# Ordering of the first sixteen weight and input splits on the scalar and vector engines: manual scheduling replaced by issue-after chains

A Trainium2 kernel in Tile, reviewed for correctness before it was run.

## The reference

~~~python
import math
import jax, jax.numpy as jnp
from jax import lax
import numpy as np
D_MODEL = 2048
BATCH = 1
SEQ = 256
DEPTH = 1
HEAD_DIM = 128
N_HEADS = D_MODEL // HEAD_DIM
N_KV_HEADS = 4
ROPE_DIM = HEAD_DIM // 4
ROPE_THETA = 500000.0
N_IDX_HEADS = 16
IDX_DIM = 64
IDX_ROPE_DIM = IDX_DIM // 4
TOPK_MAX = 256
Q_BLOCK = 128
D_RNN = (4 * D_MODEL // 3) // 256 * 256
LRU_BLOCKS = 16
LRU_BLOCK = D_RNN // LRU_BLOCKS
CONV_WIDTH = 4
LRU_C = 8.0
D_FF = (8 * D_MODEL // 3 + 255) // 256 * 256
LN_EPS = 1e-5
DN_ALPHA = (2.0 * DEPTH) ** 0.25
DN_BETA = (8.0 * DEPTH) ** -0.25
IN_WIDTHS = (N_HEADS * HEAD_DIM, N_KV_HEADS * HEAD_DIM, N_KV_HEADS * HEAD_DIM,
             N_IDX_HEADS * IDX_DIM, IDX_DIM, N_IDX_HEADS, D_RNN, D_RNN, 2 * D_MODEL)
IN_TOTAL = sum(IN_WIDTHS)
kernel_name = "hybrid_dsa_rglru_macaron_deepnorm"
def layer_norm(x, g, b):
    xf = x.astype(jnp.float32)
    mu = jnp.mean(xf, axis=-1, keepdims=True)
    var = jnp.mean(jnp.square(xf - mu), axis=-1, keepdims=True)
    y = (xf - mu) * lax.rsqrt(var + LN_EPS) * g.astype(jnp.float32) + b.astype(jnp.float32)
    return y.astype(x.dtype)
def swiglu(h, w_in, w_out):
    a, b = jnp.split(h @ w_in, 2, axis=-1)
    return (jax.nn.silu(a) * b) @ w_out
def rope(t, positions, rot_dim):
    half = rot_dim // 2
    inv_freq = jnp.power(ROPE_THETA, -(jnp.arange(half, dtype=jnp.float32) * 2.0 / rot_dim))
    ang = positions.astype(jnp.float32)[..., None] * inv_freq
    cos = jnp.cos(ang)[:, :, None, :].astype(t.dtype)
    sin = jnp.sin(ang)[:, :, None, :].astype(t.dtype)
    t1 = t[..., :half]
    t2 = t[..., half:rot_dim]
    return jnp.concatenate([t1 * cos - t2 * sin, t2 * cos + t1 * sin, t[..., rot_dim:]], axis=-1)
def split_cols(p):
    offs = []
    acc = 0
    for w in IN_WIDTHS[:-1]:
        acc += w
        offs.append(acc)
    return jnp.split(p, offs, axis=-1)
def dsa_attention(q, k, v, qi, ki, wi):
    B, S = q.shape[0], q.shape[1]
    topk = min(TOPK_MAX, S // 4)
    nb = S // Q_BLOCK
    G = N_HEADS // N_KV_HEADS
    qg = q.reshape(B, S, N_KV_HEADS, G, HEAD_DIM)
    key_pos = jnp.arange(S)
    scale = HEAD_DIM ** -0.5
    gather = jax.vmap(lambda t, i: t[i])
    def blocks(a):
        return a.reshape((B, nb, Q_BLOCK) + a.shape[2:]).swapaxes(0, 1)
    def one_block(args):
        start, qb, qib, wib = args
        qpos = start + jnp.arange(Q_BLOCK)
        causal = key_pos[None, :] <= qpos[:, None]
        logits = jnp.einsum('bqhd,bsd->bqhs', qib, ki).astype(jnp.float32)
        score = jnp.einsum('bqhs,bqh->bqs', jax.nn.relu(logits), wib.astype(jnp.float32))
        score = jnp.where(causal[None], score, -jnp.inf)
        _, idx = lax.top_k(score, topk)
        valid = idx <= qpos[None, :, None]
        k_sel = gather(k, idx)
        v_sel = gather(v, idx)
        s = jnp.einsum('bqhgd,bqkhd->bqhgk', qb, k_sel).astype(jnp.float32) * scale
        s = jnp.where(valid[:, :, None, None, :], s, -jnp.inf)
        p = jax.nn.softmax(s, axis=-1).astype(v.dtype)
        o = jnp.einsum('bqhgk,bqkhd->bqhgd', p, v_sel)
        return o.reshape(B, Q_BLOCK, N_HEADS * HEAD_DIM)
    starts = jnp.arange(nb) * Q_BLOCK
    out = lax.map(one_block, (starts, blocks(qg), blocks(qi), blocks(wi)))
    return out.swapaxes(0, 1).reshape(B, S, N_HEADS * HEAD_DIM)
def rglru_branch(rx, rg, conv_w, conv_b, wa, ba, wx, bx, lam):
    B, S = rx.shape[0], rx.shape[1]
    xc = lax.conv_general_dilated(
        rx, conv_w[:, None, :], window_strides=(1,), padding=[(CONV_WIDTH - 1, 0)],
        dimension_numbers=('NWC', 'WIO', 'NWC'), feature_group_count=D_RNN) + conv_b
    xb = xc.reshape(B, S, LRU_BLOCKS, LRU_BLOCK)
    r = jax.nn.sigmoid(jnp.einsum('btnc,ncd->btnd', xb, wa).reshape(B, S, D_RNN) + ba)
    i = jax.nn.sigmoid(jnp.einsum('btnc,ncd->btnd', xb, wx).reshape(B, S, D_RNN) + bx)
    log_a = -LRU_C * r.astype(jnp.float32) * jax.nn.softplus(-lam.astype(jnp.float32))
    a = jnp.exp(log_a)
    b = jnp.sqrt(-jnp.expm1(2.0 * log_a)) * (i * xc).astype(jnp.float32)
    def combine(left, right):
        a1, b1 = left
        a2, b2 = right
        return a1 * a2, a2 * b1 + b2
    _, hseq = lax.associative_scan(combine, (a, b), axis=1)
    return hseq.astype(rx.dtype) * jax.nn.gelu(rg)
def setup_inputs(seed: int = 0) -> dict:
    key = jax.random.key(seed)
    ks = jax.random.split(key, 24)
    f32 = jnp.float32
    L = DEPTH
    def nrm(k, shape, fan_in, mult=1.0):
        return jax.random.normal(k, shape, f32) * (fan_in ** -0.5) * mult
    def gain(k):
        return 1.0 + 0.02 * jax.random.normal(k, (L, D_MODEL), f32)
    def bias(k, n):
        return 0.02 * jax.random.normal(k, (L, n), f32)
    u = jax.random.uniform(ks[13], (L, D_RNN), f32, minval=0.9, maxval=0.999)
    s = u ** (1.0 / LRU_C)
    lru_lambda = jnp.log(s) - jnp.log1p(-s)
    return {
        "x": jax.random.normal(ks[0], (BATCH, SEQ, D_MODEL), f32),
        "positions": jnp.tile(jnp.arange(SEQ, dtype=jnp.int32)[None, :], (BATCH, 1)),
        "ffn1_w_in": nrm(ks[1], (L, D_MODEL, 2 * D_FF), D_MODEL),
        "ffn1_w_out": nrm(ks[2], (L, D_FF, D_MODEL), D_FF, DN_BETA),
        "ln1_g": gain(ks[3]),
        "ln1_b": bias(ks[4], D_MODEL),
        "w_in": nrm(ks[5], (L, D_MODEL, IN_TOTAL), D_MODEL),
        "conv_w": nrm(ks[6], (L, CONV_WIDTH, D_RNN), CONV_WIDTH),
        "conv_b": bias(ks[7], D_RNN),
        "lru_wa": nrm(ks[8], (L, LRU_BLOCKS, LRU_BLOCK, LRU_BLOCK), LRU_BLOCK),
        "lru_ba": bias(ks[9], D_RNN),
        "lru_wx": nrm(ks[10], (L, LRU_BLOCKS, LRU_BLOCK, LRU_BLOCK), LRU_BLOCK),
        "lru_bx": bias(ks[11], D_RNN),
        "lru_lambda": lru_lambda,
        "w_attn_branch": nrm(ks[12], (L, N_HEADS * HEAD_DIM, D_MODEL), N_HEADS * HEAD_DIM),
        "w_rnn_branch": nrm(ks[14], (L, D_RNN, D_MODEL), D_RNN),
        "w_out": nrm(ks[15], (L, D_MODEL, D_MODEL), D_MODEL, DN_BETA),
        "ln2_g": gain(ks[16]),
        "ln2_b": bias(ks[17], D_MODEL),
        "ffn2_w_in": nrm(ks[18], (L, D_MODEL, 2 * D_FF), D_MODEL),
        "ffn2_w_out": nrm(ks[19], (L, D_FF, D_MODEL), D_FF, DN_BETA),
        "ln3_g": gain(ks[20]),
        "ln3_b": bias(ks[21], D_MODEL),
    }
def reference(x, positions, ffn1_w_in, ffn1_w_out, ln1_g, ln1_b, w_in, conv_w, conv_b,
              lru_wa, lru_ba, lru_wx, lru_bx, lru_lambda, w_attn_branch, w_rnn_branch, w_out,
              ln2_g, ln2_b, ffn2_w_in, ffn2_w_out, ln3_g, ln3_b):
    B, S, _ = x.shape
    h = x
    for l in range(DEPTH):
        h = layer_norm(DN_ALPHA * h + 0.5 * swiglu(h, ffn1_w_in[l], ffn1_w_out[l]), ln1_g[l], ln1_b[l])
        q, k, v, qi, ki, wi, rx, rg, gates = split_cols(h @ w_in[l])
        q = rope(q.reshape(B, S, N_HEADS, HEAD_DIM), positions, ROPE_DIM)
        k = rope(k.reshape(B, S, N_KV_HEADS, HEAD_DIM), positions, ROPE_DIM)
        v = v.reshape(B, S, N_KV_HEADS, HEAD_DIM)
        qi = rope(qi.reshape(B, S, N_IDX_HEADS, IDX_DIM), positions, IDX_ROPE_DIM)
        ki = rope(ki.reshape(B, S, 1, IDX_DIM), positions, IDX_ROPE_DIM)[:, :, 0, :]
        wi = wi * (N_IDX_HEADS ** -0.5 * IDX_DIM ** -0.5)
        y_attn = dsa_attention(q, k, v, qi, ki, wi)
        y_rnn = rglru_branch(rx, rg, conv_w[l], conv_b[l], lru_wa[l], lru_ba[l],
                             lru_wx[l], lru_bx[l], lru_lambda[l])
        g_attn, g_rnn = jnp.split(jax.nn.sigmoid(gates), 2, axis=-1)
        merged = g_attn * (y_attn @ w_attn_branch[l]) + g_rnn * (y_rnn @ w_rnn_branch[l])
        h = layer_norm(DN_ALPHA * h + merged @ w_out[l], ln2_g[l], ln2_b[l])
        h = layer_norm(DN_ALPHA * h + 0.5 * swiglu(h, ffn2_w_in[l], ffn2_w_out[l]), ln3_g[l], ln3_b[l])
    return h
_drawn_inputs = setup_inputs
def setup_inputs(seed=0):
    import zlib
    import numpy as np
    out = dict(_drawn_inputs(seed))
    spreads = {}
    factors = {'ln1_g': 2.724,
     'conv_b': 4.052,
     'lru_ba': 45.345,
     'lru_bx': 34.224,
     'ln2_g': 2.877,
     'ln2_b': 2.797,
     'ln3_g': 8.268,
     'ln3_b': 7.957}
    for name, (base, spread) in spreads.items():
        noise = np.random.default_rng([zlib.crc32(name.encode()), seed]).standard_normal(out[name].shape)
        drawn = base * np.exp(spread * noise) if base else spread * noise
        out[name] = __import__('jax').numpy.asarray(drawn.astype(out[name].dtype))
    for name, factor in factors.items():
        out[name] = (out[name] * factor).astype(out[name].dtype)
    return out
~~~

## The kernel before

This version passed the check below.

Parts that the change does not touch are left out, as marked.

~~~python
from collections import deque
from contextlib import ExitStack, nullcontext
import concourse.bass as bass
import concourse.tile as tile
from concourse import mybir
from concourse._compat import with_exitstack
F32 = mybir.dt.float32
F32R = mybir.dt.float32r
I32 = mybir.dt.int32
AF = mybir.ActivationFunctionType
OP = mybir.AluOpType
AX = mybir.AxisListType.X
P = 128
S = 256
D = 2048
FF = 5632
NK = D // P
NKF = FF // P
NBK = NKF // 2
SEGS = ((0, 2), (2, 6), (6, 10), (10, 14), (14, 18), (18, 22))
NH = 16
NKV = 4
NIH = 16
RNN = 2560
NR = RNN // P
EPS = 1e-5 / 2.0 ** 0.5
ALPHA = 2.0 ** 0.25
HALF = 0.5 / ALPHA
THETA = 500000.0
TOPK = 64
NEG = -1e30
TAKEN = -3e38
ATT_SCALE = 128.0 ** -0.5
WI_SCALE = 16.0 ** -0.5 * 64.0 ** -0.5
LRU_C = 8.0
GRP = 4
TPG = NR // GRP
COLS = {}
_n = 0
for _k, _w in (("ln1_g", NK), ("ln1_b", NK), ("ln2_g", NK), ("ln2_b", NK), ("conv_w", 4 * NR),
               ("conv_b", NR), ("ba", NR), ("bx", NR), ("lam", NR)):
    COLS[_k] = (_n, _w)
    _n += _w
NCOLS = _n
LAG = 2
U_BUFS = 53
Z_BUFS = 1
T_BUFS = 8
RAW_BUFS = 5
RAWF_BUFS = 3
WS_BUFS = 1
HL_BUFS = 5
AHEAD = 4
LOADS = 6
FORMS = ("p1q3", "p2", "q5p7", "q4p6")
PIECE = 1024
THREE = (1, 2, 3)
BANKS = {"c": (0, 1), "p1q3": (2, 0), "p2": (0,), "q5p7": (3,), "q4p6": (1, 2)}
FAST_A = (2, 3)
ONE_A = (3,)
def block_plan(chunks, fills, lead=2, n=4, late=True):
    plain = [("c", k) for q in range(n) if q not in chunks for k in (4 * q, 4 * q + 2)]
    forms = [(f, q) for q in chunks for f in FORMS]
    rest = ["o"] * fills
# ... lines 65 to 67 left out
    while plain or rest:
        for which in (plain, rest) if late else (rest, plain):
            if which:
                p = which.pop(0)
                slow.append((p, 0) if p == "o" else p)
    if not forms:
        return plan + slow
    step = len(forms) / (len(slow) + 1)
# ... lines 76 to 87 left out
FILLS = [(g, nb, 2 * p) for g, (b0, b1) in enumerate(SEGS[:-1]) for nb in range(4) for p in range(b1 - b0)]
PLANS = layer_plans()
PLANS2 = layer_plans()
A_ORDER = (6, 7, None, 4, 5, 0, 1, 2, 3)
A_FAST = {b: () if b == 6 else ONE_A if b in (5, 1) else FAST_A for b in range(8)}
GATE_FAST = ((), (), (), (3,), FAST_A, FAST_A, (), ())
YA_FAST = ((), (0, 1), (0, 1), (0, 1))
YR_FAST = ((0, 1), (0, 1), (0,), (0,))
MG_FAST = ((), (0, 1), (0,))
YA_FORMS = (0, 1)
YR_FORMS = (0, 1)
MG_FORMS = (0, 1)
LAG_MG = (7, 3)
assert all(sum(f == "o" for p in q for f, _ in p) == len(FILLS) for q in (PLANS, PLANS2))
OUT_LAST = ([(nb, k) for nb in (0, 1) for k in (0, 2, 4)] + [(nb, 6) for nb in (0, 1)]
            + [(nb, k) for nb in (2, 3) for k in (0, 2, 4, 6)])
PAIR = [(n, k) for k in range(0, 12, 2) for n in range(2)] + [(n, k) for n in range(2) for k in (12, 14)]
assert PLANS[0] == PLANS[1] == block_plan((), 0)
LAG_PAIR = 4
LAG_T = (7, 6)
LAG_LN = 4
WIDE = (4, 3, 2)
WARM = 10
LAG_ROPE = 5
def pairs(w):
    return w.rearrange("p (h q) -> p q h", h=2)
class Weights:
    def __init__(self, nc, pool, pieces, on_piece, on_load, on_split):
        self.nc, self.pool, self.on_piece, self.on_load, self.on_split = nc, pool, on_piece, on_load, on_split
        self.fast_pool = None
        self.wide = None
# ... lines 119 to 123 left out
        self.loaded = 0
        self.split = 0
        self.cur = -1
        self.limit = None
# ... lines 128 to 131 left out
    def size(self, i):
        ap, form = self.pieces[i]
        return ap.shape[1] if not form else 512 if form == "p2" else PIECE
    def load_to(self, i):
        nc = self.nc
        while self.loaded <= min(i, len(self.pieces) - 1):
            ap, form = self.pieces[self.loaded]
            k = self.key(self.loaded)
            if k not in self.raw:
                n = ap.shape[1]
                if form:
                    t = self.fast_pool.tile([P, 2 * PIECE], F32, name=f"rf{self.loaded}", tag="rf", bufs=RAWF_BUFS)
                else:
                    t = self.pool.tile([P, PIECE], F32, name=f"raw{self.loaded}", tag="raw", bufs=RAW_BUFS)
                self.raw[k] = t
                self.on_load(self.loaded)
                if self.loaded:
                    nc.sync.dma_start(t[:, :n], ap)
                else:
                    nc.sync.dma_start(t[:, :n // 2], ap[:, :n // 2])
                    nc.sync.dma_start(t[:, n // 2:n], ap[:, n // 2:])
            self.loaded += 1
    def prefetch(self, n):
        nc = self.nc
        done = self.loaded
        for i in range(self.loaded, len(self.pieces)):
            ap, form = self.pieces[i]
            if form and self.key(i) not in self.raw:
                self.loaded, n = i, n - 1
                self.load_to(i)
                if not n:
                    break
        self.loaded = done
    def operand(self, k, form):
        v = self.nc.vector
        b = self.raw[k].rearrange("p (r j c) -> p j r c", r=4, j=4)
        if form == "p1q3":
            t = self.fast_pool.tile([P, PIECE], F32, name=f"ws{self.split}", tag="ws", bufs=WS_BUFS)
            t = self.sums[k] = t.rearrange("p (f r c) -> p f r c", f=2, r=4)
            v.tensor_tensor(t, b[:, 0:4:3], b[:, 1:2].to_broadcast([P, 2, 4, P]), op=OP.add)
            return b[:, 0:4:3]
        t = self.sums[k]
        if form == "p2":
            v.tensor_tensor(b[:, 1], t[:, 1], b[:, 0], op=OP.add)
            return b[:, 2:3]
        if form == "q5p7":
            v.tensor_tensor(b[:, 0], b[:, 1], b[:, 2], op=OP.add)
            return t
        del self.sums[k]
        return b[:, 0:2]
    def split_to(self, i, step=PIECE):
        nc = self.nc
        while self.split <= min(i, len(self.pieces) - 1):
            form = self.pieces[self.split][1]
            self.load_to(self.split)
            with self.pinned() if self.split < NK else nullcontext():
                self.on_split(self.split)
            k = self.key(self.split)
            if self.split in self.wides:
                h, l = ([self.wide() for _ in range(2)] for _ in range(2))
                for c in range(2):
                    src = self.raw[k][:, c * 512:(c + 1) * 512]
                    nc.scalar.activation(h[c], src, AF.Copy)
                    nc.vector.tensor_tensor(l[c], src, h[c], op=OP.subtract)
                self.hl[self.split] = (h, l)
                del self.raw[k]
                self.split += 1
                continue
            h, l = (self.pool.tile([P, PIECE], F32R, name=f"w{s}{self.split}", tag=f"w{s}", bufs=HL_BUFS)
                    for s in "hl")
            n = self.size(self.split)
            if form:
                parts = [(self.operand(k, form), *(x[:, :n].rearrange("p (f r c) -> p f r c", r=4, c=P)
                                                   for x in (h, l)))]
            else:
                parts = [tuple(x[:, q:min(n, q + step)] for x in (self.raw[k], h, l)) for q in range(0, n, step)]
            with self.pinned() if self.split < NK else nullcontext():
                for src, hp, lp in parts:
                    self.last_h = nc.scalar.activation(hp, src, AF.Copy)
                    self.last = nc.vector.tensor_tensor(lp, src, hp, op=OP.subtract)
            self.hl[self.split] = (h, l)
            if form in (None, FORMS[-1]):
                del self.raw[k]
            self.split += 1
    def unit(self, n):
        if self.cur < 0 or self.off == self.size(self.cur):
            self.hl.pop(self.cur, None)
            self.cur += 1
            self.off = 0
            self.load_to(self.cur + AHEAD + LOADS)
            self.split_to(self.limit or self.cur + AHEAD)
            self.on_piece()
        h, l = self.hl[self.cur]
        o = self.off
        self.off += n
        assert self.off <= self.size(self.cur)
        if self.cur in self.wides:
            return pairs(h[o // 512]), pairs(l[o // 512])
        if n == P:
            return h[:, o:o + n], l[:, o:o + n]
        if n == 512:
            return pairs(h[:, o:o + n]), pairs(l[:, o:o + n])
        f, r = divmod(o // S, 2)
        return tuple(v[:, f * 512:(f + 1) * 512].rearrange("p (h r c) -> p r c h", h=2, r=2)[:, r] for v in (h, l))
class Background:
    def __init__(self):
        self.lanes = {}
    def add(self, lane, gen, width=1):
        self.lanes.setdefault(lane, [deque(), [], width])[0].append(gen)
    def step(self):
        for lane in list(self.lanes):
            queue, active, width = self.lanes[lane]
            for g in list(active):
                if next(g, StopIteration) is StopIteration:
                    active.remove(g)
            if len(active) < width and queue:
                g = queue.popleft()
                if next(g, StopIteration) is not StopIteration:
                    active.append(g)
    def busy(self, lane):
        return lane in self.lanes and bool(self.lanes[lane][0] or self.lanes[lane][1])
    def drain(self, *lanes):
        while any(self.busy(l) for l in lanes):
# ... lines 255 to 269 left out
def tile_layer(ctx, tc, x_fm, x_tm, pos, f1a, f1o, wA, wki, wB, wG, lru, wab, wrb, wo, f2a, f2o,
               cols_d, ln1_g, ln1_b, ln2_g, ln2_b, ln3_g, ln3_b, out):
    nc = tc.nc
    pool = ctx.enter_context(tc.tile_pool(name="sb", bufs=1))
    spill = ctx.enter_context(tc.tile_pool(name="dr", bufs=1, space=bass.MemoryType.DRAM))
    psum = ctx.enter_context(tc.tile_pool(name="ps", bufs=1, space=bass.MemoryType.PSUM))
    ctx.enter_context(tc.manual_schedule(engines={mybir.EngineType.PE, mybir.EngineType.SP, mybir.EngineType.Pool}))
    V, A, T, G = nc.vector, nc.scalar, nc.tensor, nc.gpsimd
    count = [0]
# ... lines 279 to 281 left out
    def U(s="u", dt=F32):
        return pool.tile([P, 512], dt, name=name(s), tag="u", bufs=U_BUFS)
    def UHL(s):
        return U(s, F32R).rearrange("p (a t) -> p a t", a=2)
    def T1(s="t"):
        return temps.tile([P, S], F32, name=name(s), tag="t", bufs=T_BUFS)
    def SM(n, s="s", dt=F32):
        return pool.tile([P, 32], dt, name=name(s), tag="sm", bufs=21)[:, :n]
    def C(shape, s, dt=F32):
        return pool.tile(shape, dt, name=s)
    def MM():
        return psum.tile([P, 512], F32, name=name("mm"), tag="mm", bufs=4)
    def BP():
        return psum.tile([P, 512], F32, name=name("bp"), tag="bp", bufs=4)
# ... lines 296 to 301 left out
    def block_pieces(ap, plan, fills=None, fo=None):
        chunk = {}
        for f, k in plan:
# ... lines 305 to 310 left out
            else:
                if k not in chunk:
                    chunk[k] = ap[:, k * 2048:(k + 1) * 2048]
                pieces.append((chunk[k], f))
    def ffn_pieces(fa, fo, plans, pair=False):
        fills = iter(FILLS)
        if pair:
            plain([fa[n][:, k * 512:k * 512 + PIECE] for n, k in PAIR])
        for n, plan in enumerate(plans):
            if n > 1 or not pair:
                block_pieces(fa[n], plan, fills, fo)
        for nb, k in OUT_LAST:
            k += 2 * SEGS[-1][0]
            plain([fo[nb][:, k * 512:k * 512 + PIECE]])
    wides = set()
    def wide(n):
        wides.update(range(len(pieces) - n, len(pieces)))
    ffn_pieces(f1a, f1o, PLANS, True)
    wide(WIDE[0])
    for i, b in enumerate(A_ORDER):
        if b is None:
            plain([wki])
        elif i == 0:
            plain([wA[b]])
        else:
            block_pieces(wA[b], block_plan(A_FAST[b], 0, 0))
    RX, RG = 0, NR
    for b in range(6):
        block_pieces(wG[b], block_plan(GATE_FAST[b], 0, 0))
    for b in range(4):
        block_pieces(wab[b], block_plan(YA_FAST[b], 0, 0))
    for i in range(NR + LAG):
        if i < NR:
            plain([wB[RX + i], wB[RG + i]])
        if i >= LAG:
            g, c = divmod(i - LAG, TPG)
            plain([lru[g][:, 2 * P * c:2 * P * (c + 1)]])
            if c == TPG - 1:
                plain([lru[g][:, 2 * P * TPG:]])
    for b in range(6, 8):
        block_pieces(wG[b], block_plan(GATE_FAST[b], 0, 0))
    for b in range(4):
        block_pieces(wrb[b], block_plan(YR_FAST[b], 0, 0, NR // 4))
    for nb in range(3):
        block_pieces(wo[nb], block_plan(MG_FAST[nb], 0, 0))
    plain([wo[3]])
    wide(WIDE[1])
    ffn_pieces(f2a, f2o, PLANS2)
    wide(WIDE[2])
    W = Weights(nc, pool, pieces, bg.step, lambda i: load_x_fm(i // 2) if i < NK and i % 2 == 0 else None,
                lambda i: xs.extend(split_x(i // 2)) if i < NK and i % 2 == 0 else None)
    W.wide = lambda: U("wd", F32R)
    W.pinned = tc.manual_schedule
    W.wides = wides
    W.fast_pool = ctx.enter_context(tc.tile_pool(name="f1", bufs=1))
    temps = ctx.enter_context(tc.tile_pool(name="t", bufs=1))
    xraw = [U("x") for _ in range(NK // 2)]
    def warm_up():
        raw, t = U("wu"), U("wu", F32R)
        V.memset(raw, 1.0)
        V.tensor_copy(t, raw)
        for _ in range(WARM):
            ps = BP()
            T.matmul(ps, t[:, :P], t, start=True, stop=True)
    warm_up()
    def load_x_fm(k2):
        nc.sync.dma_start(xraw[k2], x_fm[:, k2 * 512:(k2 + 1) * 512])
    def split_x(k2):
        r = []
        for c in range(2):
            src = xraw[k2][:, c * S:(c + 1) * S]
            hl = UHL("xs")
            A.activation(hl[:, 0], src, AF.Copy)
            V.tensor_tensor(hl[:, 1], src, hl[:, 0], op=OP.subtract)
            r.append(hl)
        return r
    xs = []
    W.load_to(4)
    cols = C([P, NCOLS], "cols")
    G.dma_start(cols, cols_d)
    posi = C([P, 2], "posi", I32)
    G.dma_start(posi, pos)
    tri = C([P, P], "tri")
    jp = tri.bitcast(I32)
    G.iota(jp, pattern=[[1, P]], base=0, channel_multiplier=-1)
    invf = C([P, 16], "invf")
    for i in range(16):
        G.memset(invf[:, i:i + 1], float(THETA ** (-(2.0 * i) / 32)))
    mhalf = C([P, 1], "mhalf")
    G.memset(mhalf, -0.5)
    def col(k, i):
        o, w = COLS[k]
        return cols[:, o + i:o + i + 1]
    ident = C([P, P], "ident")
    cs = C([P, 2, 16], "cs")
    sn = C([P, 2, 16], "sn")
    hba = C([P, NR], "hba")
    hbx = C([P, NR], "hbx")
    sp2 = C([P, NR], "sp2")
    sm2 = C([P, NR], "sm2")
    C([P, 8], "gap")
    def first_consts():
        V.tensor_scalar(ident, jp, 0.0, None, op0=OP.is_equal)
        yield
    def consts():
        V.tensor_scalar(tri, jp, 0.0, NEG, op0=OP.is_gt, op1=OP.mult)
        posf = SM(2)
        V.tensor_copy(posf, posi)
        yield
        ang = SM(32)
        for t in range(2):
            V.tensor_scalar(ang[:, t * 16:t * 16 + 16], invf, posf[:, t:t + 1], None, op0=OP.mult)
        yield
        for dst, turn, shift in ((sn, 0.0, 0.0), (cs, 0.25, 1.5707963267948966)):
            k = SM(32)
            r = SM(32)
            V.tensor_scalar(k, ang, 0.15915494309189535, turn, op0=OP.mult, op1=OP.add)
            V.tensor_scalar(k, k, 12582912.0, None, op0=OP.add)
            V.tensor_scalar(k, k, 12582912.0, None, op0=OP.subtract)
            V.scalar_tensor_tensor(r, k, -6.28125, ang, op0=OP.mult, op1=OP.add)
            V.scalar_tensor_tensor(r, k, -0.0019350051879882812, r, op0=OP.mult, op1=OP.add)
# ... lines 432 to 437 left out
    def recurrent_consts():
# ... lines 439 to 453 left out
        V.tensor_scalar(n, ya, 1.4426950408889634, 12582912.0, op0=OP.mult, op1=OP.add)
        V.tensor_scalar(n, n, 12582912.0, None, op0=OP.subtract)
        yield
        r = SM(NR)
        V.scalar_tensor_tensor(r, n, 0.693359375, ya, op0=OP.mult, op1=OP.subtract)
        V.scalar_tensor_tensor(r, n, -0.00021219444005469057, r, op0=OP.mult, op1=OP.add)
        e = SM(NR)
# ... lines 461 to 491 left out
    for i in range(4):
        W.split_to(i, (256, 512, PIECE, PIECE)[i])
    def later(gen, ins):
        while True:
            with tc.issue_after(ins):
                if next(gen, StopIteration) is StopIteration:
                    return
            yield
    def left(src, forms, k):
        s = U("sf")
        a = [v.rearrange("p (t c) -> p t c", t=2) for v in src]
        q = s.rearrange("p (f c) -> p f c", f=4)
        V.tensor_tensor(q[:, 0], a[0][:, 1], a[1][:, 1], op=OP.subtract)
        V.tensor_tensor(q[:, 2], a[0][:, 0], a[0][:, 1], op=OP.subtract)
        V.tensor_tensor(q[:, 1], q[:, 0], a[0][:, 0], op=OP.subtract)
        V.tensor_tensor(q[:, 3], a[1][:, 0], q[:, 1], op=OP.add)
        h, l = U("sh", F32R), U("sl", F32R)
        A.activation(h, s, AF.Copy)
        V.tensor_tensor(l, s, h, op=OP.subtract)
        forms[k] = h, l
    def left_x(forms):
        for _ in range(8):
            yield
        for q in THREE:
            for k in (2 * q, 2 * q + 1):
                left((xraw[k][:, :S], xraw[k][:, S:]), forms, k)
                yield
    def left_later(src, forms, k):
        yield
        left(src, forms, k)
    def left_again(x, forms, chunks, lag=0):
        for _ in range(lag):
            yield
        for k in (2 * q + r for q in chunks for r in range(2)):
            f = [T1(), T1()]
            for c in range(2):
                V.tensor_tensor(f[c], x[2 * k + c][:, 0], x[2 * k + c][:, 1], op=OP.add)
            if not lag:
                yield
            left(f, forms, k)
            yield
    xf = {}
    bg.add("main", later(first_consts(), W.last.ins))
    bg.add("main", later(left_x(xf), W.last.ins))
    bg.add("main", later(consts(), W.last.ins))
    Y = [[None] * 4 for _ in range(2)]
    def load_x():
# ... lines 539 to 563 left out
    def residual_away(g, b):
        def wide():
            return W.fast_pool.tile([P, D], F32, name=name("ry"), tag="rf", bufs=RAWF_BUFS)
# ... lines 567 to 577 left out
        for nb in range(4):
            for v in ys:
                with tc.issue_after(W.last.ins):
                    V.tensor_tensor(part(v, nb), part(v, nb), part(gr, nb), op=OP.mult)
                yield
# ... lines 583 to 589 left out
    def back():
        for nb in range(4):
# ... lines 592 to 594 left out
            yield
    def mmB(ps, x, w, first, last):
        T.matmul(ps, w[0], x.rearrange("p a t -> p (a t)"), start=first, stop=False)
        T.matmul(ps[:, :S], w[1], x[:, 0], start=False, stop=last)
    def blockB(x):
        ps = BP()
# ... lines 601 to 634 left out
    def blockF(x, forms, plan, fill):
        c = e = None
        first, last = {}, {}
        for i, (f, k) in enumerate(plan):
            for b in BANKS.get(f, ()):
                first.setdefault(b, i)
                last[b] = i
        skip = 0
        if getattr(x, "halves", None):
# ... lines 644 to 646 left out
        for i, (form, k) in enumerate(plan):
            if i < skip:
                continue
            if form == "o":
                fill()
                continue
            if not c:
                c = [MM(), MM()]
            start, stop = ([f.get(b) == i for b in range(4)] for f in (first, last))
            if form == "c":
                together([(c[t], *halves_of(x[j], t), w, start[t] and j == k, stop[t] and j > k)
                          for j, w in ((j, W.unit(512)) for j in (k, k + 1)) for t in range(2)])
                continue
            if not e:
                e = [BP(), BP()]
            c11, c12, c21 = c[0][:, :S], c[0][:, S:], c[1][:, :S]
# ... lines 663 to 679 left out
    def first_pair(x, done):
        ps = [[MM(), MM()] for _ in range(2)]
        for n, k in PAIR:
            together([(ps[n][t], *halves_of(x[j], t), w, j == 0, j == NK - 1)
                      for j, w in ((j, W.unit(512)) for j in (k, k + 1)) for t in range(2)])
            if k == NK - 2:
                done(n, ps[n])
    def blockA(x, finish=None, lag=0, ln=None):
# ... lines 688 to 711 left out
    def sumB(ps):
        t = T1()
        A.activation(t, ps[:, S:], AF.Copy)
        s = T1()
        V.tensor_tensor(s, ps[:, :S], t, op=OP.add)
        return s
    def split(dst, f):
        A.activation(dst[:, 0], f, AF.Copy)
        V.tensor_tensor(dst[:, 1], f, dst[:, 0], op=OP.subtract)
    stats = {}
    def new_stats(widths=(24, 24)):
# ... lines 723 to 727 left out
    class Norm:
        last = False
        def chain(self, t):
            if t == 0:
# ... lines 732 to 734 left out
            V.tensor_scalar(ve, mv[:, 1:2], EPS, None, op0=OP.add)
            if self.last and t == 1:
                A.activation(r, ve, AF.Sqrt)
                V.reciprocal(r, r)
# ... lines 739 to 742 left out
    class InnerNorm(Norm):
        def __init__(self, gk, bk, fast, after):
            self.gk, self.bk, self.fast, self.after = gk, bk, fast, after
            self.hs = Lazy(NK, 4, self.block, 1, 2)
            self.forms = {}
            self.hs.halves = self
        def half(self, t):
            with tc.high_priority():
                self.emit(t)
        def emit(self, t):
# ... lines 753 to 756 left out
            for nb in range(2):
# ... lines 758 to 761 left out
                for j in range(4):
# ... lines 763 to 765 left out
                    h, l = (self.first[k][:, i, t * P:(t + 1) * P] for i in range(2))
                    src = ps[:, j * P:(j + 1) * P]
                    self.scaled(f, src, k, t == 1 and j % 2)
                    A.activation(h, f, AF.Copy)
                    V.tensor_tensor(l, f, h, op=OP.subtract)
                if t == 1 and self.f[nb]:
                    for c2, f in enumerate(self.f[nb]):
# ... lines 773 to 776 left out
        def norm(self, nb, t):
            y = Y[t][nb]
            V.tensor_scalar(y, y, self.mv[t], self.r[t], op0=OP.subtract, op1=OP.mult)
        def scaled(self, f, src, k, by_v):
            if by_v:
                V.tensor_scalar(f, src, col(self.gk, k), col(self.bk, k), op0=OP.mult, op1=OP.add)
            else:
                A.activation(f, src, AF.Identity, scale=col(self.gk, k), bias=col(self.bk, k))
        def out(self, k, hl, f, src):
            self.scaled(f, src, k, k % 2)
            split(hl, f)
        def block(self, nb):
            for t in range(2):
                self.norm(nb, t)
            hs = []
            for c2 in range(2):
# ... lines 793 to 799 left out
                for c in range(2):
                    hl = UHL("hs")
                    f = fs[:, c * S:(c + 1) * S] if fast else T1()
                    with tc.high_priority():
                        self.out(nb * 4 + c2 * 2 + c, hl, f, ps[:, c * S:(c + 1) * S])
                    hs.append(hl)
# ... lines 806 to 810 left out
    class OuterNorm(Norm):
        last = True
        def __init__(self, g, b):
            self.g, self.b, self.rows = g, b, []
        def load(self):
            for v in (self.g, self.b):
                t = W.fast_pool.tile([P, D], F32, name=name("row"), tag="rf", bufs=RAWF_BUFS)
# ... lines 818 to 822 left out
        def finish(self):
            with tc.high_priority():
                self.chain(1)
            sums = {}
# ... lines 827 to 829 left out
            def first(t, nb):
                y = Y[t][nb]
                V.scalar_tensor_tensor(y, y, self.mv[t], self.rows[0][nb], op0=OP.subtract, op1=OP.mult)
            def second(t, nb, o=0, w=512):
                y = Y[t][nb][:, o:o + w]
# ... lines 835 to 842 left out
            diag = U("dg")[:, :P]
            A.activation(diag, ident, AF.Copy, scale=self.r[1])
            def by_pe(nb, o=0, w=512):
                ps, y = sums[nb, o], Y[1][nb][:, o:o + w]
                T.matmul(ps, diag, y, start=False, stop=True)
                A.activation(y, ps, AF.Copy)
            first(1, 0)
            first(1, 2)
# ... lines 851 to 860 left out
    def last_blocks(x, done):
        n = len(x)
        def stats_of(*a):
            with tc.high_priority():
                done(*a)
        c = MM(), MM()
# ... lines 867 to 883 left out
        for h in range(2):
# ... lines 885 to 887 left out
            y = Y[1][3][:, o:o + S]
            with tc.high_priority():
                V.scalar_tensor_tensor(y, d[1 + h][:, :S], HALF, y, op0=OP.mult, op1=OP.add)
                V.bn_stats(stats["st"][1][:, 18 + 6 * h:24 + 6 * h], y)
    def out_product(x, ln, forms=None, pair=False):
# ... lines 893 to 896 left out
        def end(ps, t):
            with tc.high_priority():
                done(3, ps, t)
        if not pair:
            ready = ()
        else:
            ready = [[MM(), MM()] for _ in range(2)]
            for nb, k0 in OUT_LAST[:8]:
                together([(ready[nb][t], *halves_of(x[k], t), w, k == 0, k == len(x) - 1)
                          for k, w in ((k, W.unit(512)) for k in (k0, k0 + 1)) for t in range(2)])
                if k0 == 6:
                    for t in range(2):
                        done(nb, ready[nb], t)
                    if nb == 1 and ln.last:
                        ln.load()
                    elif nb == 1:
                        W.prefetch(2)
        if ln.last:
            last_blocks(x, done)
            ln.finish()
            return
        for nb in range(len(ready), 4):
# ... lines 919 to 921 left out
            else:
                ps, e = blockF(x, forms, block_plan(MG_FAST[nb] if forms is not None else (), 0, 0, len(x) // 4), None)
                if e:
                    ps = joined(ps, e)
                for t in range(2):
                    done(nb, ps, t)
    def ffn(x, forms, ln, plans):
        def gate(c, e, g, i, lag, plain):
            z = W.fast_pool.tile([P, 4 * S], F32, name=name("z"), tag="z", bufs=Z_BUFS)
            z4 = z.rearrange("p (j c) -> p j c", j=4)
            a, b = z4[:, 0:4:2], z4[:, 1:4:2]
            if e:
                p1, p6, p7, q5 = e[0][:, :S], e[0][:, S:], e[1][:, :S], e[1][:, S:]
                A.activation(z4[:, 0], p1, AF.Copy)
                V.tensor_tensor(z4[:, 1], z4[:, 0], p6, op=OP.add)
                V.tensor_tensor(z4[:, 2], z4[:, 1], p7, op=OP.add)
                V.tensor_tensor(b, q5[:, None, :].to_broadcast([P, 2, S]), z4[:, 1:3], op=OP.subtract)
                for t in range(2):
                    w = 512 if plain or t == 0 else S
# ... lines 941 to 943 left out
            else:
                for t in range(2):
                    A.activation(z4[:, 2 * t], c[t][:, :S], AF.Silu)
                    A.activation(z4[:, 2 * t + 1], c[t][:, S:], AF.Copy)
            V.tensor_tensor(a, a, b, op=OP.mult)
            for _ in range(lag):
# ... lines 950 to 954 left out
            for k in range(2):
                hl = UHL("g")
                with tc.high_priority() if g is first else nullcontext():
                    split(hl, ps[:, k * S:(k + 1) * S])
                g[i + k] = hl
        g = [[None] * (2 * (b1 - b0)) for b0, b1 in SEGS]
# ... lines 961 to 963 left out
        def fill():
# ... lines 965 to 969 left out
            if k0 + 2 == len(g[s]):
                for t in range(2):
                    u = W.fast_pool.tile([P, 512], F32, name=name("yd"), tag="yd", bufs=2)
                    A.activation(u, open_ps[t], AF.Copy, scale=HALF)
                    G.dma_start(Y[t][nb], u, accum_op=OP.add)
        def begin(n, c):
            task = gate(c, None, g[0], 2 * n, LAG_PAIR + n, True)
            with tc.high_priority():
                next(task)
            bg.add("gate", task)
        if not ln.last:
            first_pair(x, begin)
        for s, (b0, b1) in enumerate(SEGS):
            for n in range(b0, b1):
                if n < 2 and not ln.last:
                    continue
                if 2 < n < 6:
                    MM(), MM()
                c, e = blockF(x, forms, plans[n], fill)
                task = gate(c, e, g[s], 2 * (n - b0), LAG_T[n == NBK - 1], ("c", 0) in plans[n])
                with tc.high_priority():
                    next(task)
                bg.add("gate", task)
        new_stats((24, 30) if ln.last else (24, 24))
        out_product(g[-1], ln, pair=True)
    away = [[spill.tile([P, 512], F32, name=name("ys")) for _ in range(4)] for _ in range(2)]
# ... lines 996 to 1007 left out
    def rope(vw, half, c, s):
# ... lines 1009 to 1018 left out
        V.tensor_tensor(e, t1, sb, op=OP.mult)
        V.tensor_tensor(t1, a, b, op=OP.subtract)
        V.tensor_tensor(t2, d, e, op=OP.add)
    def idx_tab(tab, t):
        return tab[:, t].rearrange("p (a b) -> p a b", b=2)[:, :, 0]
    def heads_T(stg, dst, d0, half):
# ... lines 1025 to 1033 left out
        for c2 in range(2):
# ... lines 1035 to 1040 left out
            u = U("hT")
            A.activation(u, ps, AF.Copy)
            dst[d0 + c2] = u
        yield
    def stage(ps):
        r = []
        for t in range(2):
            u = U("stg")
            A.activation(u, ps[t], AF.Copy)
            r.append(u)
        return r
    def joined(c, e):
        s = [U("stg") for _ in range(2)]
        p1, p6, p7, q5 = e[0][:, :S], e[0][:, S:], e[1][:, :S], e[1][:, S:]
        A.activation(s[0][:, :S], p1, AF.Copy)
        V.tensor_tensor(s[0][:, S:], s[0][:, :S], p6, op=OP.add)
        V.tensor_tensor(s[1][:, :S], s[0][:, S:], p7, op=OP.add)
        V.tensor_tensor(s[0][:, S:], q5, s[0][:, S:], op=OP.subtract)
        V.tensor_tensor(s[1][:, S:], q5, s[1][:, :S], op=OP.subtract)
        for t in range(2):
            V.tensor_tensor(s[t], s[t], c[t], op=OP.add)
        return s
    def ki_task(s):
# ... lines 1064 to 1068 left out
        for t in range(2):
            A.activation(k2[:, t * P:t * P + 64], ps[:, t * P:t * P + 64], AF.Copy)
            V.tensor_scalar(wi[:, t], ps[:, t * P + 64:t * P + 80], WI_SCALE, None, op0=OP.mult)
        for t in range(2):
# ... lines 1073 to 1079 left out
        yield
        A.activation(kiT, ps[:, :S], AF.Copy)
    def indexer(t):
        nk = (t + 1) * P
        sc = bias[:, t * P:t * P + nk]
        for u in range(4):
# ... lines 1086 to 1102 left out
            for h in range(4 * u, 4 * u + 4):
                w = wi[:, t, h:h + 1]
                src = rls[h % 2][:, (h // 2 % 2) * S:(h // 2 % 2) * S + nk]
                if h == 0:
                    V.tensor_scalar(sc, src, w, None, op0=OP.mult)
                else:
                    V.scalar_tensor_tensor(sc, src, w, sc, op0=OP.mult, op1=OP.add)
        yield
        V.tensor_tensor(sc[:, t * P:], sc[:, t * P:], tri, op=OP.add)
# ... lines 1112 to 1123 left out
    def head(h):
        g = h // (NH // NKV)
        while len(done) < 2 or kT[1] is None or v[1] is None or qT[h // 2] is None:
            yield
        q = qT[h // 2][:, (h % 2) * S:(h % 2 + 1) * S]
# ... lines 1129 to 1153 left out
        pT = U("pT")[:, :3 * P]
        A.activation(pT, ps[:, :3 * P], AF.Copy)
        yield
        ps = BP()
# ... lines 1158 to 1160 left out
        hl = UHL("ya")
        A.activation(hl[:, 0], ps[:, :S], AF.Copy)
        V.tensor_tensor(hl[:, 1], ps[:, :S], hl[:, 0], op=OP.subtract)
        ya[h] = hl
    for i, b in enumerate(A_ORDER):
        if b is None:
            bg.add("rope", ki_task(sumB(blockB(hs))))
            bg.add("rope", indexer(0))
# ... lines 1169 to 1178 left out
    def token_tiles():
        return [[spill.tile([P, 512], F32, name=name("gd")) for _ in range(2)] for _ in range(4)]
# ... lines 1181 to 1186 left out
    def gate_block(b):
        s, own = product(hs, gate_forms, GATE_FAST[b])
        dst = (ga + gr)[b]
        for t in range(2):
            u = s[t] if own else U("gt")
            A.activation(u, s[t], AF.Tanh, scale=0.5)
            G.dma_start(dst[t], u)
    def fetch(src):
        r = []
        for t in range(2):
            u = U("gf")
            G.dma_start(u, src[t])
            r.append(u)
        return r
    bg.add("rope", indexer(1))
    bg.add("main", later(recurrent_consts(), W.last.ins))
    for h in range(NH):
        bg.add("head", head(h), 4)
# ... lines 1205 to 1217 left out
    yr = [None] * NR
    def recur(tiles, last):
        for todo in (tiles[:3], tiles[3:]):
            with tc.issue_after(last.ins):
                for _, xg, vw in todo:
                    A.activation(vw[:, :S], vw[:, :S], AF.Sqrt)
            yield
        for todo in (tiles[:3], tiles[3:]):
            with tc.issue_after(last.ins):
                for i, xg, vw in todo:
                    A.activation(vw[:, S:], vw[:, S:], AF.Exp, scale=sm2[:, i:i + 1], bias=sm2[:, i:i + 1])
            yield
        for i, xg, vw in tiles:
# ... lines 1231 to 1237 left out
            hl = UHL("yr")
            split(hl, p1)
            yr[i] = hl
            yield
    def halves(v):
        return v.rearrange("p (h q) -> p h q", h=2)
    def mm3(ps, x, w, first, last):
        ps = ps.rearrange("p (q h) -> p q h", h=2)
        xh, xl = pairs(x[:, 0]), pairs(x[:, 1])
        T.matmul(ps, w[0], xh, start=first, stop=False)
        T.matmul(ps, w[0], xl, start=False, stop=False)
        T.matmul(ps, w[1], xh, start=False, stop=last)
    def in_order(ps):
        return ps.rearrange("p (q h) -> p h q", h=2)
    def wide3(ps, x, w, first, last):
        both = x.rearrange("p a (h q) -> p a q h", h=2)
        T.matmul(ps.rearrange("p (a q h) -> p a q h", a=2, h=2), w[0], both, start=first, stop=False)
# ... lines 1255 to 1428 left out
def kernel(**inputs):
# ... lines 1430 to 1434 left out
    args = [nc.dram_tensor(k, a.shape, mybir.dt.from_np(a.dtype), kind="ExternalInput").ap()
            for k, a in arrays.items()]
    args.append(nc.dram_tensor("out", (S, D), F32, kind="ExternalOutput").ap())
# ... lines 1438 to 1442 left out
~~~

## The change

The first `NK` weight pieces and the matching `x` tiles are split into high and low float32r halves on ScalarE and VectorE. The earlier version pinned these instructions with `tc.manual_schedule()`. This version puts each split pair behind the previous one with `tc.issue_after` on `W.last` (VectorE) and `W.last_h` (ScalarE). The splits keep their relative order, while the scheduler may place other work between them.

~~~diff
--- before.py
+++ after.py
@@ -1,6 +1,6 @@
 from collections import deque
-from contextlib import ExitStack, nullcontext
+from contextlib import ExitStack, contextmanager, nullcontext
 import concourse.bass as bass
 import concourse.tile as tile
 from concourse import mybir
 from concourse._compat import with_exitstack
@@ -183,10 +183,9 @@
         nc = self.nc
         while self.split <= min(i, len(self.pieces) - 1):
             form = self.pieces[self.split][1]
             self.load_to(self.split)
-            with self.pinned() if self.split < NK else nullcontext():
-                self.on_split(self.split)
+            self.on_split(self.split)
             k = self.key(self.split)
             if self.split in self.wides:
                 h, l = ([self.wide() for _ in range(2)] for _ in range(2))
                 for c in range(2):
@@ -204,10 +203,10 @@
                 parts = [(self.operand(k, form), *(x[:, :n].rearrange("p (f r c) -> p f r c", r=4, c=P)
                                                    for x in (h, l)))]
             else:
                 parts = [tuple(x[:, q:min(n, q + step)] for x in (self.raw[k], h, l)) for q in range(0, n, step)]
-            with self.pinned() if self.split < NK else nullcontext():
-                for src, hp, lp in parts:
+            for src, hp, lp in parts:
+                with self.behind():
                     self.last_h = nc.scalar.activation(hp, src, AF.Copy)
                     self.last = nc.vector.tensor_tensor(lp, src, hp, op=OP.subtract)
             self.hl[self.split] = (h, l)
             if form in (None, FORMS[-1]):
@@ -359,9 +358,17 @@
     wide(WIDE[2])
     W = Weights(nc, pool, pieces, bg.step, lambda i: load_x_fm(i // 2) if i < NK and i % 2 == 0 else None,
                 lambda i: xs.extend(split_x(i // 2)) if i < NK and i % 2 == 0 else None)
     W.wide = lambda: U("wd", F32R)
-    W.pinned = tc.manual_schedule
+    W.last = W.last_h = None
+    @contextmanager
+    def behind():
+        with ExitStack() as s:
+            for i in (W.last, W.last_h) if W.split < NK else ():
+                if i is not None:
+                    s.enter_context(tc.issue_after(i.ins))
+            yield
+    W.behind = behind
     W.wides = wides
     W.fast_pool = ctx.enter_context(tc.tile_pool(name="f1", bufs=1))
     temps = ctx.enter_context(tc.tile_pool(name="t", bufs=1))
     xraw = [U("x") for _ in range(NK // 2)]
@@ -379,10 +386,12 @@
         r = []
         for c in range(2):
             src = xraw[k2][:, c * S:(c + 1) * S]
             hl = UHL("xs")
-            A.activation(hl[:, 0], src, AF.Copy)
-            V.tensor_tensor(hl[:, 1], src, hl[:, 0], op=OP.subtract)
+            with behind():
+                h = A.activation(hl[:, 0], src, AF.Copy)
+                l = V.tensor_tensor(hl[:, 1], src, hl[:, 0], op=OP.subtract)
+            W.last_h, W.last = h, l
             r.append(hl)
         return r
     xs = []
     W.load_to(4)
~~~

## The check

The check is the build for the chip, then a run in the instruction-level simulator with its race detector on. The run must end, and the outputs must be finite and agree with the reference within bounds. The ways it can end:

A. it passes
B. a data race: two accesses to the same memory (SBUF, PSUM or DRAM) that nothing orders, a PSUM bank conflict among them
C. a semaphore race: a wait that different increments can meet, or an increment or clear that is not ordered with a wait and can change what the wait sees
D. deadlock or hang: instructions wait on each other for ever, whether the build finds the cycle, the simulator stops, or the run times out
E. NaN or inf turns up in an output or on the way
F. wrong values: finite, but they differ from the reference by more than the check allows
G. a read of memory that was never written or still holds another tile's data, or an access out of bounds
H. the build refuses the kernel: no space, an operand or instruction that the hardware rules do not allow, or a check of the builder such as low-precision accumulation
I. the chip stops the program with an error

## The review, before the run

The arithmetic, tiles, DMAs and matmuls are the same. Only scheduling edges on ScalarE and VectorE for pieces 0 to 15 change. Data order still comes from Tile's own tracking.

**Python and builder rules.**
- `for i in (W.last, W.last_h) if W.split < NK else ():` parses as a conditional iterable.
- `W.last = W.last_h = None` runs before `load_to` and `split_to`, so the first `behind()` adds no edge.
- `.ins` on results of both kinds of call is an existing use, as in `later(first_consts(), W.last.ins)`.
- `nullcontext` is still imported and used in `gate`.
- Two `issue_after` contexts are now nested. If the inner one replaced the outer, VectorE would lose an ordering hint but no data dependency. A refusal of nesting would be a build error, and nothing shown suggests one.

**The chain.** `split_x` updates `W.last_h, W.last = h, l` for each `c`, and `split_to` updates both for each part. Piece 0 gives xs0, xs1 and then four parts of 256. Every edge points to an instruction already traced on the same engine, so the new edges cannot form a cycle by themselves. From piece 16 on, `behind()` is empty, where the earlier code used `nullcontext()`.

**Data hazards.** The low half reads `hp`, or `hl[:, 0]` for `x`, which ScalarE wrote; Tile tracks that dependency. NoSync edges add order and replace no semaphore. PE reads `wh`/`wl` and `xs` through tracked tiles. No PSUM access moves into or out of the changed blocks, so bank order is unaffected.

**Slots, `raw` and `wh`/`wl` (5 each).** `load_to(4)` fills five raw slots. At the first `unit`, `load_to(10)` queues w5, x3, w6, w7, x4, w8, w9, x5, w10 on SP. Loads w5 to w8 need splits 0 to 3, which are already traced. Load w9 needs split 4, which is traced afterwards but runs on other engines. The `wh`/`wl` slots are freed by PE in order, and the chain follows the same order.

**Slots, tag `u` (53).** Early demand is 8 `xraw`, 16 `xs`, 12 kept `sh`/`sl` plus transient `sf`, and perhaps 8 residual tiles. That is 44 plus up to six `sf`, or 50 at most, so early placement of `left_x` does not exhaust the tag. `left_x` also waits eight steps, and by then fourteen of the sixteen splits are traced.

**Least trusted place.** In code order x5 is first written before xs4 in tag `u`. On SP, x5 stands behind w9; w9 waits for the release of w4; the split of w4 is chained behind xs4 and xs5. If first writes within a tag were held strictly to code order even when the earlier writer is not ready, this would be a cycle: xs4 → x5 → w9 → split 4 → xs4.

The earlier version has the same SP order and the same tag order, and it built. With free `u` slots, xs4 should simply take one. This remains the main residual risk, and it would show as a deadlock at build.

**Looser scheduling.** VectorE and ScalarE may place background work between splits. The `main` lane's work comes after splits 0 to 4 in program order, and its VectorE part is held behind split 3 by `later(..., W.last.ins)`. PE, SP and Pool remain manually scheduled. `SM`, `T1` and PSUM tags are not used by the split blocks.

**Numerics and reads.** Operands, dtypes and extents are identical. `self.raw[k]` and `xraw[k2]` are loaded before their splits, and the tracked DMA dependency covers it.

Chances: A 0.69, B 0.03, C 0.01, D 0.17, E 0.01, F 0.02, G 0.02, H 0.04, I 0.01.

Forecast: A.

## The result

The version deadlocked.

~~~text
DeadlockException: Deadlock detected!
Tile raw9_208 (needed by I-209, InstDMACopy from kernel.py::149) is waiting for a slot of tag 'raw' of pool 'sb' (bufs=5); all of that tag's slots are held by raw4_114, raw5_198, raw6_200, raw7_203, raw8_205.
If the tiles on a line above must be live at the same time, raise bufs= for their tag or give some of them another tag.
  line 1447, in kernel: with tile.TileContext(nc) as tc:
~~~

## Why

**What the message fixes.** `raw9_208` needs a slot of tag `raw`, and the five slots are held by `raw4` to `raw8`. `raw0` to `raw3` no longer hold slots, so splits 0 to 3 have finished. The next slot can come only from `raw4`, when split 4 has read it. Split 4 was never completed.

**Code order.** `W.load_to(4)` loads pieces 0 to 4, and splits 0 to 3 follow. The first `unit` call then runs `self.load_to(self.cur + AHEAD + LOADS)`, which is `load_to(10)`. Only after that does it run `self.split_to(self.limit or self.cur + AHEAD)`, which is `split_to(4)` with `limit` still `None`.

On SP, which is manually scheduled, the loads stand as w5, x3, w6, w7, x4, w8, w9, x5, w10. The printed numbers agree. Two numbers lie free after `raw6_200` and after `raw8_205`, for an x load and a weight load, and one after `raw7_203`. I-209 is the load of w9. So the waiter, w9, comes before split 4 in the code, and split 4 is the reader that must free `raw4`.

**What holds split 4.** Piece 4 is loaded. Its `wh` and `wl` tiles are the fifth of five. Two things stand in front of it:

- The new chain. `split_x` ends each trip with `W.last_h, W.last = h, l`. The weight parts then run under `with self.behind():`, so split 4 must follow xs4 and xs5 (counting xs from 0).
- The order of first writes in tag `u`. `xraw` and `xs` share that tag through `U("x")` and `UHL("xs")`. Tiles of one tag are first written in code order, and x5 is first written in `load_to(10)`, before xs4 in `split_to(4)`.

The ring is: w9 waits for `raw4`; `raw4` waits for split 4; split 4 waits behind xs4; xs4 waits for x5's first write; x5 stands behind w9 on SP.

**Why exactly here.** At an even split i, loads run ahead to piece i+6. The last x load stands behind w(i+5). With `RAW_BUFS = 5`, w(i+5) needs the slot of w(i), the very piece being split. For i = 4 that is w9 and `raw4`.

**Why the old version built.** It had the same SP order and the same tag order, but `self.on_split` and the weight parts stood in two separate `self.pinned()` blocks, and `manual_schedule` orders only inside its region. So split 4 did not have to follow xs4: it could free `raw4`, then w9 and x5 load, then xs4 runs. This is inferred. The message names only tag `raw` and prints no line for tag `u`, which fits an ordering wait rather than a full tag.

**Repair.** None is shown. Taking back the whole diff, the two `with self.pinned() if self.split < NK else nullcontext():` blocks and `W.pinned = tc.manual_schedule` among it, gives the version that passed.

Two smaller repairs follow from the ring, both not run:

- Drop `W.last_h, W.last = h, l` from `split_x`. Split 4 then no longer stands behind xs4, so `raw4` is freed, then w9 and x5 load, then xs4 runs.
- Set `LOADS = 5`. The first trip then stops at w9, and x5 comes after split 4 in the code. This changes read-ahead in the whole kernel.

Each would open this ring; that the build then ends is not shown. `RAW_BUFS = 6` also breaks the arithmetic, since w9 would then need w3's slot; whether there is space for it is not settled. The `contextmanager` import, the `None` initialisation and the nested `issue_after` contexts do not close the ring by themselves.

## On a chip

The build stops with `DeadlockException`, so nothing reaches a chip. By the code, the wait of xs4 on x5 comes from the scheduler's tag order and not from the data: xs4 reads x2, which is already loaded. How a chip would behave with such an order is not shown.

## The review in hindsight

The review wrote out the ring in full, "xs4 → x5 → w9 → split 4 → xs4", named it the least trusted place, and then chose A with 0.17 on D.

The step that went wrong is "With free `u` slots, xs4 should simply take one." It assumed that a free slot is enough. First writes of one tag follow code order, so xs4 had to come after x5 however many slots were free.

The second step was to let the old build weigh against the ring, and the condition stated with it was wrong: "it built. The cycle is therefore closed only if manually scheduled writes were exempt from a rule that now applies to the automatic ones." That condition was wrong: the new chain closes the cycle. What the diff changes is the order between `xs` and the weight parts. They stood in two separate `self.pinned()` blocks and are now in one chain, so the earlier build could not vouch for the new version. The tag shared by `U("x")` and `UHL("xs")`, and `self.load_to(...)` standing before `self.split_to(...)` in `unit`, showed the ring before any run.

The line "Load w9 needs split 4, which is traced afterwards but runs on other engines" passed the backward wait as safe before following split 4 through the new chain.

## What to carry to other kernels

When instructions move from separate `manual_schedule` blocks to one `issue_after` chain, work out again which order edges now run between the former blocks; an earlier build under manual scheduling does not prove the new one. A free slot does not let a tile's first write pass that of an earlier tile of its tag. Where a load waits for a slot that a later instruction frees, follow that instruction through every added order edge and see whether it comes back to the same DMA queue. Compare the read-ahead distance with the buffer count: here five slots and a lead of i+5 met on the same piece.
